# A change to a kernel

A Trainium2 kernel in Tile for eight cores. Each change is traced through the code before it is run; then its result is given, and at the end why.

## The inputs

From the reference program:

~~~python
D_MODEL = 1024
BATCH = 1
SEQ = 512
DEPTH = 2
CHUNK = 64
D_MIX = D_MODEL
GM_WIDTH = D_MIX // 2
GM_HEADS = 8
GM_HEAD_DIM = GM_WIDTH // GM_HEADS
GM_BLOCK = 128
SB_WIDTH = D_MIX - GM_WIDTH
SB_HEADS = 8
SB_HEAD_DIM = SB_WIDTH // SB_HEADS
SB_BLOCK = 128
IN_COLS = 2 * GM_WIDTH + 3 * SB_WIDTH
PEER_HEADS = 8
PEER_QUERY_DIM = 256
PEER_HALF = PEER_QUERY_DIM // 2
N_KEYS = 128
N_EXPERTS = N_KEYS * N_KEYS
PEER_TOPK = 16
PEER_BLOCK = 128
ADA_SCALE = 0.5
EPS = 1e-6
kernel_name = "hybrid_gmlp_stickbreaking_peer_adaln"
_drawn_inputs = setup_float32
def setup_float32(seed: int = 0) -> dict:
    key = jax.random.key(0)
    ks = jax.random.split(key, 20)
    f32 = jnp.float32
    nrm = lambda k, shape, s: jax.random.normal(k, shape, f32) * s
    L, D = DEPTH, D_MODEL
    return {
        "x": nrm(ks[0], (BATCH, SEQ, D), 1.0),
        "c": nrm(ks[1], (BATCH, D), 1.0),
        "ada_w": nrm(ks[2], (L, D, 6 * D), ADA_SCALE * D ** -0.5),
        "ada_b": nrm(ks[3], (L, 6 * D), 0.02),
        "norm_mix": 1.0 + nrm(ks[4], (L, D), 0.05),
        "norm_ffn": 1.0 + nrm(ks[5], (L, D), 0.05),
        "w_in": nrm(ks[6], (L, D, IN_COLS), D ** -0.5),
        "gm_ws": nrm(ks[7], (L, GM_HEADS, GM_BLOCK, GM_BLOCK), GM_BLOCK ** -0.5),
        "gm_bs": 1.0 + nrm(ks[8], (L, GM_HEADS, GM_BLOCK), 0.1),
        "gm_vnorm": 1.0 + nrm(ks[9], (L, GM_WIDTH), 0.05),
        "out_norm_a": 1.0 + nrm(ks[10], (L, GM_WIDTH), 0.05),
        "out_norm_b": 1.0 + nrm(ks[11], (L, SB_WIDTH), 0.05),
        "w_out": nrm(ks[12], (L, D_MIX, D), D_MIX ** -0.5),
        "peer_wq": nrm(ks[13], (L, D, PEER_HEADS * PEER_QUERY_DIM), D ** -0.5),
        "peer_k1": nrm(ks[14], (L, N_KEYS, PEER_HALF), PEER_HALF ** -0.5),
        "peer_k2": nrm(ks[15], (L, N_KEYS, PEER_HALF), PEER_HALF ** -0.5),
        "peer_u": nrm(ks[16], (L, N_EXPERTS, D), D ** -0.5),
        "peer_v": nrm(ks[17], (L, N_EXPERTS, D), PEER_HEADS ** -0.5),
        "final_norm": 1.0 + nrm(ks[18], (D,), 0.05),
    }
def setup_float32(seed=0):
    import zlib
    import numpy as np
    out = dict(_drawn_inputs(seed))
    spreads = {}
    factors = {'norm_ffn': 2.988, 'gm_vnorm': 4.664, 'out_norm_a': 3.31, 'out_norm_b': 3.27}
    for name, (base, spread) in spreads.items():
        noise = np.random.default_rng([zlib.crc32(name.encode()), seed]).standard_normal(out[name].shape)
        drawn = base * np.exp(spread * noise) if base else spread * noise
        out[name] = __import__('jax').numpy.asarray(drawn.astype(out[name].dtype))
    for name, factor in factors.items():
        out[name] = (out[name] * factor).astype(out[name].dtype)
    return out
def setup_inputs():
    return {k: jnp.asarray(v).astype(jnp.bfloat16) for k, v in setup_float32(0).items()}
~~~

## The kernel

This version passes the check below. Parts that the changes do not touch are left out, as marked.

~~~python
import heapq
import itertools
import concourse.bass as bass
from concourse import mybir
f32, bf, i32, u16 = mybir.dt.float32, mybir.dt.bfloat16, mybir.dt.int32, mybir.dt.uint16
AF = mybir.ActivationFunctionType
ALU = mybir.AluOpType
AX = mybir.AxisListType
W8 = ("core_a", "core_b", "hbm")
EPS = 1e-6
GROUPS = [list(range(8))]
L, D, NT = 2, 1024, 4
SKEW = 4.0
UX = 10
D0, D1, D2 = 3, 2, 1
PU0 = 15
PU1 = 15
HW = ("op", {"G": 1.11})
NACT, NEF, NEM, NGR = 3, 3, 2, 2
AHEAD = 3
RAW = 1
VWAIT = 11
NUN = 4
ADAEFF = 1.2
WARM = 65
UFIRST = True
D3 = 3
VW = 4
CP = ((0, 10, 20, 30), (40, 50, 60, 70))
VP = ((0, 10, 20, 30), (40, 50, 60, 70))
UP = ((0, 10, 20, 30), (40, 50, 60, 70))
def input_shard_spec():
    return {
        "gm_ws": (None, W8, None, None),
        "gm_bs": (None, W8, None),
        "gm_vnorm": (None, W8),
        "peer_wq": (None, None, W8),
        "peer_u": (None, W8, None),
        "peer_v": (None, W8, None),
    }
class Plan:
    LAT = 0.16
    def __init__(self, res):
        self.now, self.seq = 0.0, itertools.count()
        self.time, self.free_at, self.ready = [], {}, []
        self.res, self.blocked, self.events, self.waiters = dict(res), {}, set(), {}
    def spawn(self, gen, prio, at=None, pending=None):
        heapq.heappush(self.time, (self.now if at is None else at, next(self.seq), gen, prio, pending))
    def set(self, ev):
        self.events.add(ev)
        for gen, prio in self.waiters.pop(ev, []):
            self.spawn(gen, prio)
    def step(self, gen, prio, pending):
        while True:
            try:
                cmd, arg = pending or next(gen)
            except StopIteration:
                return
            pending = None
            if cmd == "op":
                self.ready.append((prio, next(self.seq), arg, gen))
                return
            if cmd == "wait":
                self.spawn(gen, prio, self.now + arg)
                return
            if cmd == "prio":
                prio = arg
            elif cmd == "get":
                if self.res[arg] > 0:
                    self.res[arg] -= 1
                else:
                    heapq.heappush(self.blocked.setdefault(arg, []), (prio, next(self.seq), gen))
                    return
            elif cmd == "put":
                if self.blocked.get(arg):
                    p, _, g = heapq.heappop(self.blocked[arg])
                    self.spawn(g, p)
                else:
                    self.res[arg] += 1
            elif cmd == "ev" and arg not in self.events:
                self.waiters.setdefault(arg, []).append((gen, prio))
                return
    def run(self):
        while self.time or self.ready:
            granted = True
            while granted:
                granted = False
                self.ready.sort(key=lambda r: r[:2])
                for n, (prio, _, opts, gen) in enumerate(self.ready):
                    free = [(c, e) for e, c in opts.items() if self.free_at.get(e, 0.0) <= self.now + 1e-9]
                    if free:
                        cost, eng = min(free, key=lambda f: (f[1] != "A", f))
                        del self.ready[n]
                        self.free_at[eng] = self.now + cost
                        heapq.heappush(self.time, (self.now + cost, next(self.seq), None, prio, None))
                        self.grant(gen, prio, eng, cost)
                        granted = True
                        break
            if not self.time:
                assert not self.ready
                break
            t, _, gen, prio, pending = heapq.heappop(self.time)
            self.now = max(self.now, t)
            if gen is not None:
                self.step(gen, prio, pending)
        assert not self.waiters and not any(self.blocked.values()), (self.waiters, self.blocked)
    def grant(self, gen, prio, eng, cost):
        try:
            nxt = gen.send(eng)
        except StopIteration:
            return
        self.spawn(gen, prio, self.now + cost + self.LAT, nxt)
def V(c):
    return "op", {"V": c}
def A(c):
    return "op", {"A": c}
def P(c):
    return "op", {"P": c}
def G(c):
    return "op", {"G": c}
def X(v, a):
    return "op", {"V": v, "A": a}
def VG(v, g):
    return "op", {"V": v, "G": g}
def GET(t):
    return "get", t
def PUT(t):
    return "put", t
def WAIT(d):
    return "wait", d
def EV(e):
    return "ev", e
def kernel(tc, ins, outs):
# ... lines 134 to 136 left out
    pid = sync.partition_id()
    plan = Plan({"pm": 4, "pu": 2, "pv": 2, "un": NUN, "ef": NEF, "em": NEM, "act": NACT, "gr": NGR, "DMA": 1,
                 "en": 1, "stick": 1, "mix": 2, "topk": 1, "gs": 1, "norm": 3, "pb": 2, "om": 1, "prm": 2})
    def cprio(l, j):
        return CP[l][j]
    with tc.sbuf_pool(name="const", bufs=1) as cp, \
# ... lines 143 to 145 left out
        def psum(shape, dt, tag, name):
            return pp.tile(shape, dt, tag=tag, bufs={"pu": 2, "pv": 2, "pm": 4}[tag], name=name)
        def pm(shape, dt=f32, name="pm"):
            return psum(shape, dt, "pm", name)
        warm = cp.tile([128, 1], f32, name="warm")
        vec.memset(warm[:], 0.0)
        act.activation(warm[:], warm[:], AF.Gelu_apprx_tanh)
        vrow = cp.tile([128, 128], bf, name="vrow")
# ... lines 154 to 156 left out
        def late_vectors():
            sync.dma_start(out=vrow2[0:16, :], in_=ins["norm_ffn"].rearrange("l (k p) -> (l k) p", p=128))
            sync.dma_start(out=vrow2[16:18, 0:64], in_=ins["out_norm_a"].rearrange("l (r c) -> r l c", c=64)[bass.ds(pid, 1), :, :])
            sync.dma_start(out=vrow2[16:18, 64:128], in_=ins["out_norm_b"].rearrange("l (r c) -> r l c", c=64)[bass.ds(pid, 1), :, :])
            sync.dma_start(out=vrow2[18:20, :], in_=ins["gm_bs"].rearrange("l h p -> (l h) p"))
            sync.dma_start(out=vrow2[20:28, :], in_=ins["final_norm"].rearrange("(k p) -> k p", p=128))
        vrow2 = cp.tile([64, 128], bf, name="vrow2")
        vec.memset(vrow2[:], 0.0)
        xin = wk.tile([128, 1024], bf, tag="un", bufs=NUN, name="xin")[0:64, 0:D]
        xsrc = ins["x"][0].rearrange("(j c i) d -> c j i d", j=4, c=8)
        def load_x():
            sync.dma_start(out=xin, in_=xsrc[bass.ds(pid, 1), :, :, :])
            sync.dma_start(out=vrow[8:20, :], in_=ins["ada_b"].rearrange("l (i r p) -> r (l i) p", r=8, p=128)[bass.ds(pid, 1), :, :])
        onesf = cp.tile([128, 128], f32, name="onesf")
        vec.memset(onesf[:], 1.0)
        identf = cp.tile([128, 128], f32, name="identf")
        pool_e.affine_select(out=identf[:], in_=onesf[:], pattern=[[-1, 128]], compare_op=ALU.is_equal,
                             fill=0.0, base=0, channel_multiplier=1)
        ident = cp.tile([128, 128], bf, name="ident")
        vec.tensor_copy(ident[:], identf[:])
        ones = cp.tile([128, 128], bf, name="ones")
        vec.memset(ones[:], 1.0)
        iota = cp.tile([128, 128], bf, name="iota")
        pool_e.iota(iota[:], pattern=[[1, 128]], base=0, channel_multiplier=0, allow_small_or_imprecise_dtypes=True)
        iota4 = cp.tile([128, 128, 4], bf, name="iota4")
        vec.tensor_copy(iota4[:], iota[:].unsqueeze(2).to_broadcast([128, 128, 4]))
        zer = cp.tile([128, 128], f32, name="zer")
        vec.memset(zer[:], 0.0)
        masknf = wk.tile([128, 128], f32, tag="h1", bufs=3, name="masknf")
        pool_e.affine_select(out=masknf[:], in_=zer[:], pattern=[[-1, 128]], compare_op=ALU.is_gt,
                             fill=-1e30, base=0, channel_multiplier=1)
        mhalf = cp.tile([128, 2], f32, name="mhalf")
        vec.memset(mhalf[:], -0.5)
        maskn = cp.tile([128, 128], bf, name="maskn")
        vec.tensor_copy(maskn[:], masknf[:])
        self32 = cp.tile([128, 16], f32, name="self32")
        vec.tensor_reduce(out=self32[:], in_=identf[:].rearrange("p (r i) -> p i r", i=16), axis=AX.X, op=ALU.add)
        sel = cp.tile([128, 16], bf, name="sel")
        vec.tensor_copy(sel[:], self32[:])
        issued = []
        def load(parts, depth, eff=1.0):
            yield GET("DMA")
            for nbytes, emit in parts:
                ins_ = emit()
                if ins_ is not None:
                    issued.append(ins_.ins)
                    if len(issued) > depth:
                        tc.add_manual_dep(issued[-1], issued[-1 - depth].name,
                                          mybir.DependencyInfo(mybir.DependencyClass.Sync, mybir.DependencyReason.DATA),
                                          reason="short DMA queues")
                dt = nbytes / 330e3 * eff
                yield WAIT(max(dt + 0.05, (dt + 2.0) / depth))
            yield PUT("DMA")
        adaw, w_in, w_out, wq, kT, wsT, vg = ({} for _ in range(7))
        uT, vt = {}, {}
        def load_ada(l, depth, parts):
            src = ins["ada_w"][l].rearrange("(k p) (i r c) -> r i p k c", p=128, i=6, r=8)
            for t in parts:
                a = wp.tile([128, 2, 8, 128], bf, tag=f"vt{4 * l + t}", bufs=1, name=f"adaw{l}_{t}")
                adaw[l, t] = a
                yield from load([(128 * 2048, lambda z=z: sync.dma_start(
                    out=a[:, z, :, :], in_=src[bass.ds(pid, 1), 2 * t + z, :, :, :])) for z in range(2)], depth, ADAEFF)
            if parts[0] == 0:
                plan.spawn(modulation(l, 0, 2), (0 if l == 0 else 500), plan.now + 2.0)
            if parts[-1] == 2:
                plan.spawn(modulation(l, 2, 6), (5 if l == 0 else 500), plan.now + 2.0)
        def load_in(l, depth):
            w = wp.tile([128, 8, 320], bf, tag="w_in", bufs=1, name=f"w_in{l}")
            src = ins["w_in"][l].rearrange("(k p) (g h c) -> g p k h c", p=128, g=5, h=8)
            for slot, g in enumerate((0, 1, 4, 2, 3)):
                if l == 0 and slot == 2:
                    yield EV(("sent", 0, 0))
                    yield WAIT(0.3)
                yield from load([(128 * 8 * 128, lambda: sync.dma_start(
                    out=w[:, :, slot * 64:slot * 64 + 64], in_=src[g, :, :, bass.ds(pid, 1), :]))], depth, 1.8)
            w_in[l] = w
            def small():
                vg[l] = wp.tile([128, 64], bf, tag="vg", bufs=2, name=f"vg{l}")
                sync.dma_start(out=vg[l][:], in_=ins["gm_vnorm"][l:l + 1, :].to_broadcast([128, 64]))
                wsr = wk.tile([128, 128], bf, tag="wsr", bufs=2, name=f"wsr{l}")
                sync.dma_start(out=wsr[:], in_=ins["gm_ws"][l, 0])
                plan.spawn(ws_transpose(l, wsr), 20, plan.now + 2.5)
            yield from load([(128 * 3 * 128, small)], depth)
        def ws_transpose(l, wsr):
            yield GET("pm")
            yield P(0.07)
            p = pm([128, 128], bf, "wsp")
            pe.transpose(p[:], wsr[:], ident[:])
            yield V(0.2)
            t = wp.tile([128, 128], bf, tag="wsT", bufs=2, name=f"wsT{l}")
            vec.tensor_copy(t[:], p[:])
            vec.memset(t[64:128, 0:64], 0.0)
            wsT[l] = t
            yield PUT("pm")
            plan.set(("mixw", l))
        def load_out(l, depth):
            wo = wp.tile([128, 1024], bf, tag="w_out", bufs=1, name=f"w_out{l}")
            so = ins["w_out"][l].rearrange("(ab r c) d -> ab r c d", ab=2, c=64)
            def emit():
                sync.dma_start(out=wo[0:64, :], in_=so[0, bass.ds(pid, 1), :, :])
                return sync.dma_start(out=wo[64:128, :], in_=so[1, bass.ds(pid, 1), :, :])
            yield from load([(128 * 2048, emit)], depth)
            w_out[l] = wo
            yield WAIT(2.0)
            plan.set(("w_out", l))
        def load_keys(l, depth):
            wq[l] = wp.tile([128, 8, 256], bf, tag="wq", bufs=1, name=f"wq{l}")
            src = ins["peer_wq"][l].rearrange("(k p) c -> p k c", p=128)
            yield from load([(128 * 2048, lambda z=z: sync.dma_start(out=wq[l][:, 4 * z:4 * z + 4, :], in_=src[:, 4 * z:4 * z + 4, :]))
                             for z in range(2)], depth)
            kr = []
            def emit2():
                for h, nm in enumerate(("peer_k1", "peer_k2")):
                    kr.append(wk.tile([128, 128], bf, tag="wsr", bufs=2, name=f"kr{l}{h}"))
                    sync.dma_start(out=kr[h][:], in_=ins[nm][l])
            yield from load([(128 * 512, emit2)], depth)
            plan.spawn(key_transpose(l, kr), 20, plan.now + 2.0)
        def key_transpose(l, kr):
            yield GET("pm")
            yield P(0.15)
            p = pm([128, 2, 128], bf, "wsp")
            for h in range(2):
                pe.transpose(p[:, h, :], kr[h][:], ident[:])
            yield X(0.25, 0.27)
            kT[l] = wp.tile([128, 2, 128], bf, tag="kT", bufs=2, name=f"kT{l}")
            vec.tensor_copy(kT[l][:], p[:])
            yield PUT("pm")
            plan.set(("keyw", l))
        def load_u(l, prio, depth, part):
            src = ins["peer_u"][l].rearrange("(e p) d -> p e d", p=128)
            for e in part:
                yield GET("un")
                un = wk.tile([128, 1024], bf, tag="un", bufs=NUN, name=f"un{l}_{e}")
                yield from load([(128 * 2048, lambda: sync.dma_start(out=un[:], in_=src[:, e, :]))], depth)
                plan.spawn(u_transpose(l, e, un, prio), prio, plan.now + 2.0)
        def u_transpose(l, e, un, prio):
            if l > 0 and e >= UX:
                yield EV(("u_free", l - 1, e))
            yield GET("pu")
            p = None
            for kk in range(2):
                yield P(0.27)
                if p is None:
                    p = psum([128, 8, 128], bf, "pu", "up")
                for k in range(4 * kk, 4 * kk + 4):
                    pe.transpose(p[:, k, :], un[:, 128 * k:128 * k + 128], ident[:])
            yield PUT("un")
            eng = yield X(0.6, 0.9)
            t = wp.tile([128, 8, 128], bf, tag=f"uT{e + 16 * (l > 0 and e < UX)}", bufs=1, name=f"uT{l}_{e}")
            (vec.tensor_copy if eng == "V" else act.copy)(t[:], p[:])
            uT[l, e] = t
            yield PUT("pu")
            plan.set(("uT", l, e))
        def load_v(l, depth, part=range(8)):
            src = ins["peer_v"][l].rearrange("(e p) d -> p e d", p=128)
            for e2 in part:
                if l > 0:
                    yield EV(("v_free", l - 1, e2))
                else:
                    yield EV(("ada", 0 if e2 < 4 else 1))
                t = wp.tile([128, 2, 1024], bf, tag=f"vt{e2}", bufs=1, name=f"vt{l}_{e2}")
                vt[l, e2] = t
                yield from load([(128 * 2048, lambda z=z: sync.dma_start(out=t[:, z, :], in_=src[:, 2 * e2 + z, :]))
                                 for z in range(2)], depth)
                plan.spawn(later(2.0, ("vt", l, e2)), 0)
        uses = {}
        def used(ev, n=NT):
            uses[ev] = uses.get(ev, 0) + 1
            if uses[ev] == n:
                plan.set(ev)
        def later(d, ev):
            yield WAIT(d)
            plan.set(ev)
        queued, triggers = [], []
        def behind(ins_, other):
            tc.add_manual_dep(ins_, other.name, mybir.DependencyInfo(mybir.DependencyClass.NoSync, mybir.DependencyReason.DATA),
                              reason="Pool's order")
        def in_order(bi):
            if queued:
                behind(bi.ins, queued[-1])
            queued.append(bi.ins)
        def exchange(dst, src, stream, **pat):
            with tc.collective(replica_groups=GROUPS, shared_outs=[dst], sems=1, stream=stream) as cc:
                (recv,) = cc.sems
                inc = cc.remote_dma_broadcast_einops(dst, src, remote_sem=recv, **pat)
                if len(triggers) >= AHEAD:
                    for signal in cc.barrier_signals[:1]:
                        behind(signal, triggers[-AHEAD])
                in_order(cc.triggers[-1])
                triggers.append(cc.triggers[-1].ins)
                cc.wait_inc(recv, inc, acquire=[dst])
        vcol = cp.tile([128, 64], f32, name="vcol")
        cact = cp.tile([128, 8], bf, name="cact")
        xt = [cp.tile([128, 8, 16], f32, name=f"x{j}") for j in range(NT)]
        mods = {}
        def vectors():
            yield WAIT(4.2)
            yield GET("pm")
            yield P(0.07)
            pvv = pm([128, 64], bf, "pvv")
            pe.transpose(pvv[:], vrow[0:64, :], ident[0:64, 0:64])
# ... lines 358 to 361 left out
            th = cp.tile([128, 8], f32, name="silu_t")
            act.activation(th[:], vcol[:, 0:8], AF.Tanh, scale=0.5)
            yield V(0.08)
            sil = cp.tile([128, 8], f32, name="sil")
            vec.scalar_tensor_tensor(sil[:], th[:], 1.0, vcol[:, 0:8], ALU.add, ALU.mult)
            yield V(0.08)
            vec.tensor_scalar(cact[:], sil[:], 0.5, None, ALU.mult)
            yield WAIT(0.0)
            plan.set("vec")
        def vectors2():
            yield WAIT(2.0)
            yield GET("pm")
            yield P(0.07)
            pvv = pm([128, 64], bf, "pvv")
            pe.transpose(pvv[:], vrow2[:], ident[0:64, 0:64])
            yield V(0.2)
            vec.tensor_copy(vcol[:, 36:64], pvv[:, 0:28])
            yield PUT("pm")
            plan.set("vec2")
        def tokens():
            yield WAIT(3.2)
            yield GET("pm")
            yield P(0.3)
# ... lines 385 to 387 left out
            for j in range(NT):
                yield V(0.2)
                vec.tensor_copy(xt[j][:], p[:, :, 16 * j:16 * j + 16])
                yield WAIT(0.0)
                plan.set(("x", j))
            yield PUT("pm")
        def modulation(l, i0, i1):
            yield EV("vec")
            n = i1 - i0
            yield GET("pm")
            yield P(8 * n * 0.03)
            p = pm([128, 8], f32, "pmod")
            for i in range(i0, i1):
                for k in range(8):
                    pe.matmul(p[:, i - i0:i - i0 + 1], lhsT=adaw[l, i // 2][:, i % 2, k, :],
                              rhs=cact[:, k:k + 1], start=(k == 0), stop=(k == 7))
            yield V(0.1)
            m = wk.tile([128, 4], f32, tag="msend", bufs=2, name=f"msend{l}_{i0}")
            vec.tensor_add(m[:, 0:n], p[:, 0:n], vcol[:, 8 + 6 * l + i0:8 + 6 * l + i1])
            yield PUT("pm")
            if i1 == 6:
                plan.set(("ada", l))
            me = cp.tile([128, 8, n], f32, name=f"mod{l}_{i0}")
            exchange(me[:], m[:, 0:n], "mod", repeat="R p f -> S p R f")
            plan.set(("sent", l, i0))
            yield WAIT(3.0 if l == 0 else 10.0)
            if i0 == 0:
                yield V(0.2)
                a1 = cp.tile([128, 8], f32, name=f"a1_{l}")
                vec.scalar_tensor_tensor(a1[:], me[:, :, 1], 1.0, vcol[:, 20 + 8 * l:28 + 8 * l], ALU.add, ALU.mult)
                mods[l] = dict(b1=me[:, :, 0], a1=a1[:])
                yield WAIT(0.0)
                plan.set(("mod", l))
            else:
                yield EV("vec2")
                yield EV(("mod", l))
                yield V(0.1)
                a2 = cp.tile([128, 8], f32, name=f"a2_{l}")
                vec.scalar_tensor_tensor(a2[:], me[:, :, 2], 1.0, vcol[:, 36 + 8 * l:44 + 8 * l], ALU.add, ALU.mult)
                mods[l].update(g1=me[:, :, 0], b2=me[:, :, 1], a2=a2[:], g2=me[:, :, 3])
                yield WAIT(0.0)
                plan.set(("mod2", l))
        def bc_k(ap, n):
            return ap.unsqueeze(1).to_broadcast([ap.shape[0], n, ap.shape[1]])
        def bc_in(ap, n):
            return ap.unsqueeze(2).to_broadcast([ap.shape[0], ap.shape[1], n])
        def rsqrt(ss, n, shape, nm, tag):
            yield V(0.08)
            x1 = wk.tile(shape, f32, tag="rs_x" + tag, bufs=3, name=f"rsx_{nm}")
            vec.tensor_scalar(x1[:], ss, 1.0 / n, EPS, ALU.mult, ALU.add)
            yield G(0.34 + 0.165 * shape[1])
            y = wk.tile(shape, f32, tag="rs_y" + tag, bufs=3, name=f"rsy_{nm}")
            in_order(pool_e.tensor_tensor(y[:], x1[:], mhalf[0:shape[0], 0:shape[1]], ALU.pow))
            return y[:]
        def spread(r, m, nm):
            yield G(0.3 * m)
            dg = wk.tile([16, m, 16], f32, tag=f"dg{m}", bufs=3, name=f"dg_{nm}")
            for i in range(m):
                in_order(pool_e.tensor_scalar(dg[:, i, :], identf[0:16, 0:16], r[:, i:i + 1], None, ALU.mult))
            yield GET("pm")
            yield P(0.12)
            p = pm([128, m, 16], f32, "prow")
            pe.matmul(p[:], lhsT=onesf[0:16, :], rhs=dg[:], start=True, stop=True)
            return p
        def rstd(src, n, nm):
            yield GET("norm")
            yield A(0.2)
            sq = wk.tile([128, 8, 16], bf, tag="xsq", bufs=3, name=f"xsq_{nm}")
# ... lines 456 to 464 left out
        def norm_h(l, j, a, b, tag):
            nm = f"{tag}{l}_{j}"
            h = wk.tile([128, 8, 16], bf, tag="h", bufs=3, name=f"h_{nm}")
            if a is not None:
                xa = wk.tile([128, 8, 16], f32, tag="h1", bufs=3, name=f"h1_{nm}")
# ... lines 470 to 478 left out
            else:
                h2 = wk.tile([128, 8, 16], f32, tag="h2", bufs=3, name=f"h2_{nm}")
# ... lines 481 to 487 left out
        def put_pm():
            yield PUT("pm")
        def scale_x(j, xa, a, done):
            yield V(0.2)
            vec.tensor_mul(xa[:], xt[j][:], bc_in(a, 16))
            yield WAIT(0.0)
            plan.set(done)
        def norm_ag(l, j, a, b, tag):
            nm = f"{tag}{l}_{j}"
            h = yield from norm_h(l, j, a, b, tag)
            yield GET("e" + tag)
            e = wk.tile([128, 8, 8, 16], bf, tag="e" + tag, bufs={"m": NEM, "f": NEF}[tag], name=f"e_{nm}")
            exchange(e[:], h[:], "ag" + tag + str(j % 2), repeat="R p k i -> S p R k i")
            yield WAIT(2.7)
            yield PUT("norm")
            return e
        def resid(j, p, g, nm, k0=0, k1=8):
            yield V(0.07 + 0.058 * (k1 - k0))
            t = wk.tile([128, 8, 16], f32, tag="res2", bufs=2, name=f"res_{nm}")
            vec.tensor_mul(t[:, k0:k1, :], p, bc_in(g[:, k0:k1], 16))
            vec.tensor_add(xt[j][:, k0:k1, :], xt[j][:, k0:k1, :], t[:, k0:k1, :])
        kT_s, sv_s = {}, {}
        def stick(l, j, hk, y, done):
            nm = f"{l}_{j}"
            if l not in kT_s:
                kT_s[l] = wk.tile([64, 512], bf, tag="kTs", bufs=2, name=f"kTs{l}")
# ... lines 514 to 521 left out
            qT = wk.tile([64, 128], bf, tag="qT", bufs=2, name=f"qT{nm}")
# ... lines 523 to 538 left out
            tht = wk.tile([128, 512], f32, tag="tht", bufs=1, name=f"tht{nm}")
# ... lines 540 to 542 left out
            keep = wk.tile([128, 512], f32, tag="keep", bufs=1, name=f"keep{nm}")
            if eng == "V":
                vec.tensor_scalar(keep[:, 0:Wd], tht[:, 0:Wd], -0.5, 0.5, ALU.mult, ALU.add)
            else:
                act.activation(keep[:, 0:Wd], tht[:, 0:Wd], AF.Copy, bias=0.5, scale=-0.5)
            cum = wk.tile([128, 516], f32, tag="cum", bufs=1, name=f"cum{nm}")
# ... lines 549 to 553 left out
            aw = wk.tile([128, 512], bf, tag="aw", bufs=2, name=f"aw{nm}")
# ... lines 555 to 561 left out
            aT = wk.tile([128, 512], bf, tag="aT", bufs=2, name=f"aT{nm}")
# ... lines 563 to 572 left out
            eng = yield X(0.13, 0.1)
            (vec.tensor_copy if eng == "V" else act.copy)(y[:, 64:128], pyb[:])
            yield PUT("pm")
            plan.set(done)
        def put_en(ev):
            yield EV(ev)
            yield PUT("en")
        def modulate(en, e, k, m, done):
            eng = yield X(0.26, 0.39)
            dst, src = en[:, k, :].rearrange("p (r i) -> p r i", i=16), e[:, :, k, :]
            if eng == "V":
                vec.tensor_scalar(dst, src, m["a1"][:, k:k + 1], m["b1"][:, k:k + 1], ALU.mult, ALU.add)
            else:
                act.activation(dst, src, AF.Identity, scale=m["a1"][:, k:k + 1], bias=m["b1"][:, k:k + 1])
            yield WAIT(0.0)
            plan.set(done)
        def half_ss(y, ss, ab, done):
            yield A(0.24)
            junk = wk.tile([128, 64], bf, tag="junk2", bufs=3, name="junk_y")
            act.activation(junk[:], y[:, 64 * ab:64 * ab + 64], AF.Square,
                           accum_out=ss[:, ab:ab + 1])
            plan.set(done)
        def mixer(l, j):
# ... lines 596 to 598 left out
            if raw:
                e = yield from norm_ag(l, j, None, None, "m")
                yield EV(("mod", l))
            else:
                yield EV(("mod", l))
                e = yield from norm_ag(l, j, mods[l]["a1"], mods[l]["b1"], "m")
# ... lines 605 to 607 left out
            y = wk.tile([128, 128], bf, tag="y", bufs=2, name=f"y{nm}")
            ss = wk.tile([128, 2], f32, tag="ss", bufs=2, name=f"ss{nm}")
# ... lines 610 to 613 left out
            en = wk.tile([128, 8, 128], bf, tag="en", bufs=1, name=f"en{nm}")
            if raw:
# ... lines 616 to 619 left out
                plan.spawn(stick(l, j, lambda k: en[:, k, :], y, ("stick", l, j)), n)
            else:
                eng = yield X(0.34, 0.95)
                (vec.tensor_copy if eng == "V" else act.copy)(
                    en[:].rearrange("p k (r i) -> p k r i", i=16), e[:].rearrange("p r k i -> p k r i"))
            yield GET("pm")
            yield P(0.8)
            puv = pm([128, 192], f32, "puv")
            for k in range(8):
                pe.matmul(puv[:], lhsT=en[:, k, :], rhs=w[:, k, 0:192], start=(k == 0), stop=(k == 7))
            used(("w_in_free", l), 2 * NT)
            if raw:
                plan.spawn(put_en(("k", l, j)), 0)
            else:
                yield PUT("en")
            yield A(0.16)
            guv = wk.tile([128, 128], f32, tag="guv", bufs=2, name=f"guv{nm}")
            act.activation(guv[:], puv[:, 0:128], AF.Gelu_apprx_tanh)
            yield V(0.13)
            sv = wk.tile([128, 64], bf, tag="sv", bufs=8, name=f"sv{nm}")
            vec.tensor_scalar(sv[:], puv[:, 128:192], 0.5, None, ALU.mult)
            sv_s[l, j] = sv
            yield PUT("pm")
            plan.set(("sv", l, j))
            yield A(0.24)
            junk = wk.tile([128, 64], f32, tag="junk", bufs=2, name=f"junk{nm}")
            ssv = wk.tile([128, 1], f32, tag="ssv", bufs=2, name=f"ssv{nm}")
            act.activation(junk[:], guv[:, 64:128], AF.Square, accum_out=ssv[:])
            rv = yield from rsqrt(ssv[:], 64, [128, 1], "v" + nm, "v")
            yield V(0.2)
            vh = wk.tile([128, 64], bf, tag="vh", bufs=2, name=f"vh{nm}")
            vec.scalar_tensor_tensor(vh[:], guv[:, 64:128], rv, vg[l][:], ALU.mult, ALU.mult)
            yield GET("pm")
            yield P(0.04)
            pz = pm([128, 64], f32, "pz")
            pe.matmul(pz[:], lhsT=wsT[l][:], rhs=vh[:], start=True, stop=True)
            yield V(0.2)
            vec.scalar_tensor_tensor(y[:, 0:64], pz[:], vcol[:, 54 + l:55 + l], guv[:, 0:64], ALU.add, ALU.mult)
            yield PUT("pm")
            plan.spawn(half_ss(y, ss, 0, ("ssa", l, j)), n)
            yield EV(("stick", l, j))
            plan.spawn(half_ss(y, ss, 1, ("ssb", l, j)), n)
            yield PUT("em")
            yield EV(("ssb", l, j))
            yield EV(("ssa", l, j))
            ssr = wk.tile([128, 8, 2], f32, tag="ssr", bufs=2, name=f"ssr{nm}")
            exchange(ssr[:], ss[:], "ss" + str(j % 2), repeat="R p f -> S p R f")
            yield WAIT(2.2)
            yield V(0.1)
            sst = wk.tile([128, 2], f32, tag="sst", bufs=2, name=f"sst{nm}")
            vec.tensor_reduce(out=sst[:], in_=ssr[:].rearrange("p r f -> p f r"), axis=AX.X, op=ALU.add)
            ry = yield from rsqrt(sst[:], 512, [128, 2], "y" + nm, "y")
            yield V(0.3)
            yn = wk.tile([128, 128], bf, tag="yn", bufs=2, name=f"yn{nm}")
            for ab in range(2):
                vec.tensor_scalar(yn[:, 64 * ab:64 * ab + 64], y[:, 64 * ab:64 * ab + 64], ry[:, ab:ab + 1], None, ALU.mult)
            yield GET("pm")
            yield P(0.07)
            py = pm([128, 128], bf, "py")
            pe.transpose(py[:], yn[:], ident[:])
            yield A(0.26)
            yT = wk.tile([128, 128], bf, tag="yT", bufs=2, name=f"yT{nm}")
            act.mul(yT[:], py[:], vcol[:, 52 + l:53 + l])
            yield PUT("pm")
            yield EV(("w_out", l))
            yield GET("om")
            om = wk.tile([128, 1024], bf, tag="om", bufs=1, name=f"om{nm}")
            for h in range(2):
                plan.spawn(out_part(l, yT, om, h, ("om", l, j, h)), n)
            for h in range(2):
                yield EV(("om", l, j, h))
            yield PUT("mix")
            yield GET("prm")
            prm = wk.tile([128, 1024], bf, tag="prm", bufs=2, name=f"prm{nm}")
            exchange(prm[:], om[:], "y" + str(j % 2), rearrange="R (S i) f -> S (R i) f")
            yield WAIT(2.9)
            yield PUT("om")
            yield GET("pm")
# ... lines 698 to 705 left out
        def out_part(l, yT, om, h, done):
            yield GET("pm")
            yield P(0.27)
            p = pm([128, 512], f32, "pop")
            pe.matmul(p[:], lhsT=yT[:], rhs=w_out[l][:, 512 * h:512 * h + 512], start=True, stop=True)
            used(("w_out_free", l), 2 * NT)
            eng = yield X(0.6, 0.48)
            (vec.tensor_copy if eng == "V" else act.copy)(om[:, 512 * h:512 * h + 512], p[:])
            yield PUT("pm")
            plan.set(done)
        def gate(l, j, e):
# ... lines 717 to 728 left out
            qs = wk.tile([128, 2, 128], bf, tag="qs", bufs=2, name=f"qs{nm}")
# ... lines 730 to 739 left out
            s = wk.tile([128, 2, 128], f32, tag="s", bufs=2, name=f"s{nm}")
            act.copy(s[:], psc[:])
            yield PUT("pm")
            vv = wk.tile([128, 2, 16], f32, tag="vv", bufs=2, name=f"vv{nm}")
            ii = wk.tile([128, 2, 16], u16, tag="ii", bufs=2, name=f"ii{nm}")
            s2 = wk.tile([128, 2, 128], f32, tag="s2", bufs=1, name=f"s2{nm}")
            yield V(0.42)
            for h in range(2):
                vec.max(vv[:, h, 0:8], s[:, h, :])
            yield V(0.82)
            for h in range(2):
# ... lines 751 to 754 left out
            for h in range(2):
                vec.max(vv[:, h, 8:16], s2[:, h, :])
            yield V(0.42)
            for h in range(2):
                vec.max_index(ii[:, h, 8:16], vv[:, h, 8:16], s2[:, h, :])
            yield V(0.42)
            cand = wk.tile([128, 16, 16], f32, tag="cand", bufs=1, name=f"cand{nm}")
            vec.tensor_add(cand[:], bc_in(vv[:, 0, :], 16), bc_k(vv[:, 1, :], 16))
            iib = wk.tile([128, 2, 16], bf, tag="iib", bufs=2, name=f"iib{nm}")
            vec.tensor_copy(iib[:], ii[:])
            cflat = cand[:].rearrange("p a b -> p (a b)")
            tv = wk.tile([128, 16], f32, tag="tv", bufs=2, name=f"tv{nm}")
            tp = wk.tile([128, 16], u16, tag="tp", bufs=2, name=f"tp{nm}")
            c2 = wk.tile([128, 256], f32, tag="c2", bufs=1, name=f"c2{nm}")
            yield V(0.34)
            vec.max(tv[:, 0:8], cflat)
            yield V(0.68)
            vec.match_replace(c2[:], tv[:, 0:8], cflat, -3.0e38)
            vec.max_index(tp[:, 0:8], tv[:, 0:8], cflat)
            yield V(0.34)
            vec.max(tv[:, 8:16], c2[:])
            yield V(0.48)
            vec.max_index(tp[:, 8:16], tv[:, 8:16], c2[:])
            dd = wk.tile([128, 16], f32, tag="dd", bufs=2, name=f"dd{nm}")
            vec.tensor_scalar(dd[:], tv[:], tv[:, 0:1], None, ALU.subtract)
            trip = wk.tile([128, 3, 16], bf, tag="trip", bufs=2, name=f"trip{nm}")
            plan.spawn(softmax(l, j, dd, trip), cprio(l, j), plan.now + 0.6)
            yield V(0.15)
            ab = wk.tile([128, 2, 16], u16, tag="ab", bufs=2, name=f"ab{nm}")
# ... lines 784 to 786 left out
            abf = wk.tile([128, 2, 16], bf, tag="abf", bufs=2, name=f"abf{nm}")
            vec.tensor_copy(abf[:], ab[:])
            eq = wk.tile([128, 2, 16, 16], bf, tag="eq", bufs=1, name=f"eq{nm}")
            pr = wk.tile([128, 2, 16, 16], bf, tag="pr", bufs=1, name=f"pr{nm}")
# ... lines 791 to 806 left out
            ts = wk.tile([16, 3, 128], bf, tag="ts", bufs=2, name=f"ts{nm}")
            act.copy(ts[:], pt[:])
            prr = wk.tile([128, 3, 16], bf, tag="prr", bufs=2, name=f"prr{nm}")
            exchange(prr[:], ts[:].rearrange("k q (s i) -> k q s i", i=16), "x" + str(j % 2), rearrange="R k q S i -> S (R k) q i")
            yield PUT("pm")
            yield WAIT(1.9)
            yield PUT("topk")
            yield GET("gs")
            gs = wk.tile([128, 8, 16, 16], bf, tag="gs", bufs=1, name=f"gs{nm}")
            done = []
            for q in range(4):
                oa = wk.tile([128, 128, 4], bf, tag="oa", bufs=2, name=f"oa{nm}{q}")
                ob = wk.tile([128, 128, 4], bf, tag="ob", bufs=2, name=f"ob{nm}{q}")
                tok = slice(4 * q, 4 * q + 4)
                yield V(0.335)
                vec.tensor_tensor(oa[:], iota4[:], bc_k(prr[:, 0, tok], 128), ALU.is_equal)
                plan.spawn(hot_weigh(oa, prr[:, 2, tok], ("oa", l, j, q)), cprio(l, j), plan.now + 0.4)
                yield V(0.335)
                vec.tensor_tensor(ob[:], iota4[:], bc_k(prr[:, 1, tok], 128), ALU.is_equal)
                plan.spawn(gate_rows(l, j, oa, ob, gs, q, ("g", l, j, q)), cprio(l, j), plan.now + 0.5)
            for q in range(4):
                yield EV(("g", l, j, q))
            yield GET("gr")
            gr = wk.tile([128, 8, 16, 16], bf, tag="gr", bufs=NGR, name=f"gr{nm}")
            exchange(gr[:], gs[:], "g" + str(j % 2), rearrange="R p S e i -> S p R e i")
            yield WAIT(3.2)
            yield PUT("gs")
            return gr
        def softmax(l, j, dd, trip):
            nm = f"{l}_{j}"
            yield A(0.11)
            tt = wk.tile([128, 16], f32, tag="tt", bufs=2, name=f"tt{nm}")
            act.activation(tt[:], dd[:], AF.Tanh, scale=0.5)
            yield V(0.08)
            den = wk.tile([128, 16], f32, tag="den", bufs=2, name=f"den{nm}")
            vec.tensor_scalar(den[:], tt[:], -1.0, 1.0, ALU.mult, ALU.add)
            yield V(0.17)
            rden = wk.tile([128, 16], f32, tag="rden", bufs=2, name=f"rden{nm}")
            vec.reciprocal(rden[:], den[:])
            yield V(0.09)
            ex = wk.tile([128, 16], f32, tag="ex", bufs=2, name=f"ex{nm}")
            se = wk.tile([128, 1], f32, tag="se", bufs=2, name=f"se{nm}")
            vec.scalar_tensor_tensor(ex[:], tt[:], 1.0, rden[:], ALU.add, ALU.mult, accum_out=se[:])
            yield V(0.08)
            rs = wk.tile([128, 1], f32, tag="rs", bufs=2, name=f"rs{nm}")
            vec.reciprocal(rs[:], se[:])
            yield V(0.14)
            vec.tensor_scalar(trip[:, 2, :], ex[:], rs[:], None, ALU.mult)
            yield WAIT(0.0)
            plan.set(("smax", l, j))
        def hot_weigh(oa, g, done):
            eng = yield HW
            if eng == "V":
                vec.tensor_mul(oa[:], oa[:], bc_k(g, 128))
            else:
                in_order(pool_e.tensor_mul(oa[:], oa[:], bc_k(g, 128)))
            yield WAIT(0.0)
            plan.set(done)
        def gate_rows(l, j, oa, ob, gs, q, done):
            yield EV(("oa", l, j, q))
            yield GET("pm")
            yield P(0.28)
            pg = pm([128, 4, 128], f32, "pg")
            for z in range(4):
                pe.matmul(pg[:, z, :], lhsT=ob[:, :, z], rhs=oa[:, :, z], start=True, stop=True)
            eng = yield X(0.6, 0.48)
            dst = gs[:, :, :, 4 * q:4 * q + 4].rearrange("p s e z -> p z (s e)")
            (vec.tensor_copy if eng == "V" else act.copy)(dst, pg[:])
            yield PUT("pm")
            plan.set(done)
        ats = {}
        def experts_in(l, j, e):
            yield GET("act")
            at = wk.tile([128, 16, 128], bf, tag="act", bufs=NACT, name=f"act{l}_{j}")
# ... lines 881 to 900 left out
        def experts_out(l, j, gr):
# ... lines 902 to 908 left out
            pb = wk.tile([128, 1024], bf, tag="pb", bufs=2, name=f"pb{nm}")
# ... lines 910 to 912 left out
            pr = wk.tile([128, 1024], bf, tag="prs", bufs=2, name=f"prs{nm}")
# ... lines 914 to 924 left out
            exchange(pr[:], pb[:], "p" + str(j % 2), rearrange="R (S i) f -> S (R i) f")
            yield WAIT(2.7)
            yield GET("pm")
            yield P(0.24)
# ... lines 929 to 934 left out
        def add_half(l, j, h, pb, pr):
# ... lines 936 to 938 left out
            exchange(pr[:, 512 * h:512 * h + 512], pb[:, 512 * h:512 * h + 512], "p" + str(h), rearrange="R (S i) f -> S (R i) f")
            yield WAIT(2.5)
            yield GET("pm")
            yield P(0.12)
# ... lines 943 to 948 left out
        def weigh(l, j, at, gr):
            for q in range(4):
                yield V(0.34)
                sl = at[:, 4 * q:4 * q + 4, :].rearrange("p e (r i) -> p e r i", i=16)
                vec.tensor_mul(sl, sl, gr[:, :, 4 * q:4 * q + 4, :].rearrange("p r e i -> p e r i"))
                yield WAIT(0.0)
                plan.set(("wa", l, j, q))
            yield PUT("gr")
        def half(l, j, h, at, pb):
            for q in range(4):
                yield EV(("wa", l, j, q))
            for e2 in range(VW):
                yield EV(("vt", l, e2))
            last = l == L - 1 and j == NT - 1
            if last and h:
# ... lines 964 to 966 left out
            for q in range(4):
                yield EV(("wa", l, j, q))
                for e2 in (2 * q, 2 * q + 1):
                    yield EV(("vt", l, e2))
                    yield P(0.53)
                    if p is None:
                        p = psum([128, 512], f32, "pv", "pv")
                    for e in (2 * e2, 2 * e2 + 1):
                        pe.matmul(p[:], lhsT=at[:, e, :], rhs=vt[l, e2][:, e % 2, 512 * h:512 * h + 512],
                                  start=(e == 0), stop=(e == 15))
                    if h == 1:
                        used(("v_free", l, e2))
            if last:
                plan.set(("pv", h))
            eng = yield X(0.6, 0.48)
            (vec.tensor_copy if eng == "V" else act.copy)(pb[:, 512 * h:512 * h + 512], p[:])
            yield PUT("pv")
            plan.set(("pb", l, j, h))
        od = out[0].rearrange("(j r i) d -> j (r i) d", j=4, r=8)
        def token_rstd(j):
            yield A(0.2)
            sq = wk.tile([128, 8, 16], bf, tag="xsq", bufs=3, name=f"xsq_m{L}_{j}")
# ... lines 989 to 999 left out
        def final(j):
# ... lines 1001 to 1003 left out
            h = wk.tile([128, 8, 16], bf, tag="h", bufs=3, name=f"h_m{L}_{j}")
            vec.tensor_mul(h[:], xt[j][:], bc_in(vcol[:, 56:64], 16))
            yield EV(("ss", j))
            fo = wk.tile([16, 8, 128], bf, tag="fo", bufs=1, name=f"fo{j}")
# ... lines 1008 to 1012 left out
            fa = wk.tile([128, D], bf, tag="prs", bufs=2, name=f"fa{j}")
            exchange(fa[:], fo[:].rearrange("p k c -> p (k c)"), "agm" + str(j % 2), repeat="R i f -> S (R i) f")
            yield WAIT(2.7)
            sync.dma_start(out=od[j], in_=fa[:])
            yield WAIT(2.0)
        def final_half(j, z, h, fo):
            yield GET("pm")
# ... lines 1020 to 1027 left out
            if eng == "V":
                vec.tensor_scalar(fo[:, 4 * z:4 * z + 4, :], p[:], fr[j], None, ALU.mult)
            else:
                act.mul(fo[:, 4 * z:4 * z + 4, :], p[:], fr[j])
            yield PUT("pm")
            plan.set(("fo", j, z))
        def chain(j):
            yield EV(("x", j))
            for l in range(L):
                n = l * NT + j
                yield "prio", cprio(l, j)
                yield from mixer(l, j)
                yield EV(("mod2", l))
                e = yield from norm_ag(l, j, mods[l]["a2"], mods[l]["b2"], "f")
                plan.spawn(experts_in(l, j, e), 1000 + UP[l][j])
                gr = yield from gate(l, j, e)
                yield from experts_out(l, j, gr)
            yield from final(j)
        def loads():
# ... lines 1047 to 1049 left out
            yield from load_in(0, 5)
            yield from load_ada(0, D0, (1, 2))
            yield from load([(16384, late_vectors)], D0)
            plan.spawn(loads_u0(), 0 if UFIRST else 2)
            yield WAIT(0.01)
            plan.spawn(vectors2(), 5)
            yield from load_out(0, D0)
            yield from load_keys(0, D0)
            if VWAIT:
                yield EV(("uT", 0, VWAIT))
            yield from load_v(0, D1, range(4))
            yield from load_ada(1, D1, (0, 1, 2))
            yield from load_v(0, D1, range(4, 8))
            plan.spawn(loads_u1(), 0)
            yield EV(("w_in_free", 0))
            yield from load_in(1, D1)
            yield EV(("w_out_free", 0))
            yield from load_out(1, D1)
        def loads_u0():
            yield from load_u(0, PU0, D0, range(16))
            yield from load_u(1, PU1, D0, range(UX))
        def loads_u1():
            yield from load_u(1, 1000, D2, range(UX, 16))
        def loads_k1():
            yield EV(("wq_free", 0))
            yield from load_keys(1, D2)
        def loads_v1():
            yield EV(("v_free", 0, 0))
            yield from load_v(1, D3)
        def keep_warm(t, until):
            yield GET("pv")
            if not until():
                d = psum([128, 512], f32, "pv", f"warm{t}")
                plan.spawn(warm_part(d, until, ("warm", t, 0)), 10 ** 6)
                plan.spawn(warm_part(d, until, ("warm", t, 1)), 10 ** 6, plan.now + 0.2)
                for h in range(2):
                    yield EV(("warm", t, h))
            yield PUT("pv")
        def warm_part(d, until, done):
            while not until():
                yield P(0.12)
                n = 128 if plan.now < 15.0 else 192
                pe.matmul(d[:, 0:n], lhsT=ones[:], rhs=iota4[:, 0:n // 4, :].rearrange("p a b -> p (a b)"), start=True, stop=True)
            plan.set(done)
        if WARM:
            plan.spawn(keep_warm(0, lambda: plan.now > WARM), 0, 1.0)
        plan.spawn(vectors(), 0)
        plan.spawn(loads(), 1)
# ... lines 1098 to 1101 left out
        with tc.manual_schedule(engines={mybir.EngineType.PE, mybir.EngineType.Activation, mybir.EngineType.DVE, mybir.EngineType.SP}):
            plan.run()
        print("planned", plan.now)
~~~

## The check

Each version is built for the chip and then run in the instruction-level simulator with its race detector on. The run must end, and the outputs must be finite and agree with the reference within bounds. A version can fail by a data race, a semaphore race, a deadlock, NaN or inf, wrong values, a read of memory that it has not written, or a refusal by the build. The simulator fills memory that was never written with NaN and refuses most reads of bytes that still belong to an earlier tile. Tile gives a tile its slot at its first write; tiles of one tag take their slots in the order in which the code first writes them, while other ready work may be reordered; a deadlock over slots is found when the kernel is built.

## Change 1, to the kernel above

~~~diff
--- before.py
+++ after.py
@@ -12,16 +12,17 @@
 L, D, NT = 2, 1024, 4
 SKEW = 4.0
 UX = 10
-D0, D1, D2 = 3, 2, 1
-PU0 = 15
-PU1 = 15
+D0, D1, D2 = 4, 3, 1
+PU0 = 5
+PU1 = 5
 HW = ("op", {"G": 1.11})
 NACT, NEF, NEM, NGR = 3, 3, 2, 2
 AHEAD = 3
 RAW = 1
-VWAIT = 11
+VWAIT = 8
 NUN = 4
-ADAEFF = 1.2
+ADAEFF = 1.85
+LATD = 2.9
 WARM = 65
 UFIRST = True
 D3 = 3
@@ -205,7 +206,7 @@
                                           mybir.DependencyInfo(mybir.DependencyClass.Sync, mybir.DependencyReason.DATA),
                                           reason="short DMA queues")
                 dt = nbytes / 330e3 * eff
-                yield WAIT(max(dt + 0.05, (dt + 2.0) / depth))
+                yield WAIT(max(dt + 0.1, (dt + 2.3) / depth))
             yield PUT("DMA")
         adaw, w_in, w_out, wq, kT, wsT, vg = ({} for _ in range(7))
         uT, vt = {}, {}
@@ -219,7 +220,7 @@
             if parts[0] == 0:
                 plan.spawn(modulation(l, 0, 2), (0 if l == 0 else 500), plan.now + 2.0)
             if parts[-1] == 2:
-                plan.spawn(modulation(l, 2, 6), (5 if l == 0 else 500), plan.now + 2.0)
+                plan.spawn(modulation(l, 2, 6), (5 if l == 0 else 500), plan.now + LATD)
         def load_in(l, depth):
             w = wp.tile([128, 8, 320], bf, tag="w_in", bufs=1, name=f"w_in{l}")
             src = ins["w_in"][l].rearrange("(k p) (g h c) -> g p k h c", p=128, g=5, h=8)
@@ -270,7 +271,7 @@
                     kr.append(wk.tile([128, 128], bf, tag="wsr", bufs=2, name=f"kr{l}{h}"))
                     sync.dma_start(out=kr[h][:], in_=ins[nm][l])
             yield from load([(128 * 512, emit2)], depth)
-            plan.spawn(key_transpose(l, kr), 20, plan.now + 2.0)
+            plan.spawn(key_transpose(l, kr), 20, plan.now + LATD)
         def key_transpose(l, kr):
             yield GET("pm")
             yield P(0.15)
@@ -288,7 +289,7 @@
                 yield GET("un")
                 un = wk.tile([128, 1024], bf, tag="un", bufs=NUN, name=f"un{l}_{e}")
                 yield from load([(128 * 2048, lambda: sync.dma_start(out=un[:], in_=src[:, e, :]))], depth)
-                plan.spawn(u_transpose(l, e, un, prio), prio, plan.now + 2.0)
+                plan.spawn(u_transpose(l, e, un, prio), prio, plan.now + LATD)
         def u_transpose(l, e, un, prio):
             if l > 0 and e >= UX:
                 yield EV(("u_free", l - 1, e))
@@ -318,7 +319,7 @@
                 vt[l, e2] = t
                 yield from load([(128 * 2048, lambda z=z: sync.dma_start(out=t[:, z, :], in_=src[:, 2 * e2 + z, :]))
                                  for z in range(2)], depth)
-                plan.spawn(later(2.0, ("vt", l, e2)), 0)
+                plan.spawn(later(LATD, ("vt", l, e2)), 0)
         uses = {}
         def used(ev, n=NT):
             uses[ev] = uses.get(ev, 0) + 1
@@ -653,6 +654,7 @@
             yield P(0.04)
             pz = pm([128, 64], f32, "pz")
             pe.matmul(pz[:], lhsT=wsT[l][:], rhs=vh[:], start=True, stop=True)
+            yield EV("vec2")
             yield V(0.2)
             vec.scalar_tensor_tensor(y[:, 0:64], pz[:], vcol[:, 54 + l:55 + l], guv[:, 0:64], ALU.add, ALU.mult)
             yield PUT("pm")
~~~

### Trace

1. The hunks, in order.
   - Constants: D0 3→4, D1 2→3, PU0/PU1 15→5, VWAIT 11→8, ADAEFF 1.2→1.85, new `LATD = 2.9`. No tile shape, tag or bufs count changes.
   - `load`: the planner's wait becomes `max(dt + 0.1, (dt + 2.3) / depth)`.
   - `load_ada`, `load_keys`, `load_u`, `load_v`: the delays of `modulation(l, 2, 6)`, `key_transpose`, `u_transpose` and the `("vt", l, e2)` event go from 2.0 to LATD. Tags met include vt*, wsr, un, uT*.
   - `mixer`: `yield EV("vec2")` between the `pz` matmul and the DVE read of `vcol[:, 54 + l:55 + l]`, while one `pm` PSUM tile is held.

2. What the numbers mean to the machine. `Plan.run` works on the host and fixes the emission order; `WAIT` emits no instruction. Tile derives waits from accesses, so, as long as each writer is emitted before its reader, an early or late guess by the planner costs time and not order. What can break is emission order: a read emitted before its writer, a planner stall (the assertion ending `run`), or a slot wait on an access emitted later.

3. The DMA chain. Each load whose emit returns an instruction appends to `issued`; if `len(issued) > depth`, a Sync dependency goes to `issued[-1 - depth]`. At depth 4 the fifth entry waits on the first, the sixth on the second. Where depth drops from 4 to 1, the new entry waits on its direct predecessor. Every edge points to an earlier DMA on the same SP queue, so these edges form no cycle. The Trainium skill's DMA page says that DMAs on one queue do not complete in order; a lost dependency would matter if readers leaned on it, but readers of `un`, `vt` and `wq` are ordered by Tile's tracking of the tile. `late_vectors` and `small` return None and stay out of `issued`, so the index never meets None.

4. Who writes `vcol` column 54 + l before the moved read? `late_vectors` puts `gm_bs` in rows 18:20 of `vrow2`; `vectors2` copies `pvv[:, 0:28]` into `vcol[:, 36:64]`; row 18 lands at 54. The old code had no wait here. New times: each of the four ada loads of parts (1, 2) has dt = 262144/330e3·1.85 = 1.47, giving max(1.57, 0.94) = 1.57, so about 6.3 against about 4.0 before. `vectors2` therefore comes later, and a mixer could emit its read first. The new EV forces the copy to be emitted earlier. The read of `vcol[:, 52 + l:53 + l]` for `yT` follows in the same generator. Column 36 + 8l in `modulation` already waits for "vec2". Column 56 on is read in `final`, after mixers. Columns 20 to 35 are outside this copy and their writer lies in the part-left-out `vectors`, untouched. The read is covered.

5. Can the wait stall the planner? The mixer holds one `pm` of 4 while waiting, and `vectors2` needs `GET("pm")`. Mixers past `norm_ag` hold "em", which has NEM = 2, and `PUT("em")` comes after `pz`; so at most two `pm` units are parked. Two remain for `vectors2`, `modulation`, `ws_transpose` and `stick`. Does any of these park on vec2 with `pm` held? `modulation` does `PUT("pm")` before its `EV("vec2")`. The printed parts of `stick` never wait for vec2; its left-out lines are untouched.

6. Does "vec2" itself depend on a mixer? The spawn of `vectors2` comes after `load_in(0, 5)`, `load_ada(0, D0, (1, 2))` and late_vectors. The only event among them is `EV(("sent", 0, 0))`, set by `modulation(0, 0, 2)`, which waits for "vec" and `pm`. "DMA" is not held across that wait, since `load` puts it back. No mixer is in the chain.

7. PSUM slots while `pz` is parked. `pm` has bufs 4 and the planner admits 4 holders, so when `vectors2` emits `pvv`, at most three other `pm` tiles lack their last emitted access. Tile's slots come from a free pool, so the fourth slot can serve repeatedly while `pz` keeps its own. A strict ring would be dangerous here, but nothing printed makes it one. Banks add up to pu 2 + pv 2 + pm 4 = 8, as before.

8. `un` slots. `load_u` gets "un" first; with 4 permits plus `xin` in the same tag, the fourth `un` tile takes the slot of `xin`. Its read is in `tokens`, which waits 3.2, while `loads_u0` starts after `load_in(0)` and about 6 units of ada loads. `u_transpose` for l = 0 needs only "pu", then puts "un". For l = 1, e < 10 goes to tags uT16..uT25, no event needed.

9. Can `loads_u1` starve layer 0 of `un`? Its transposes e = 10..13 can hold all four permits until `("u_free", 0, e)`, which depends on layer 0 having been used. VWAIT 8 makes the v loads begin earlier, with e = 9..15 possibly pending. Before `loads_u1` come 4 + 3 + 4 double loads. Each `load` returns "DMA", and in the heap `loads_u0` (prio 0) beats `loads` (prio 1). So at least one u load fits per double load when a permit is free; seven are needed and eleven gaps exist, each about 2 to 3 units against a permit cycle of roughly 4 for four permits. Layer 0 is complete before `loads_u1` competes.

10. `vt` tags, bufs 1. adaw0 uses vt0..2 and adaw1 uses vt4..6. `load_v(0)` awaits `("ada", 0)` or `("ada", 1)`, set after the matmuls that read them; layer 1 awaits `("v_free", 0, e2)`. These are events and do not depend on LATD. `uT` reuse for e >= 10 is gated likewise by u_free.

11. `wsr`, bufs 2: wsr0, kr00, kr01, wsr1, kr10, kr11. Could kr01 be emitted before the wsr0 transpose? `ws_transpose(0)` comes 2.5 after `load_in(0)`, and kr01 follows 6.3 of ada, late vectors, w_out and two wq loads. kr11 may be emitted shortly before wsr1's transpose; SP would then wait on PE. For a cycle, PE would need an earlier-emitted op fed by a DMA behind kr11, and such transposes come LATD after their load, later than before. No cycle shows.

12. Priorities. PU 5 puts u transposes ahead of mixers at 10 and up; each emits 0.27 of PE work twice, so mixers proceed. Exchanges use the same plan on every core, since `pid` only enters addresses, so trigger order matches across cores. Arithmetic is unchanged.

13. Weighing. No fault was found. The riskiest access is the read of `vcol[:, 54 + l]`, now that ADAEFF delays `vectors2`; `yield EV("vec2")` closes it, and the two-permit limit of "em" keeps the wait from stalling. Some doubt stays with slot order in the reshuffled emission. The forecast is a pass.

Verdict before the run: it passes the check (chance of passing: 83 in 100).

### Result

The version passed the check.

## Why change 1 passed

A near version read memory that it had not written, or went out of bounds:

~~~text
concourse.bass_interp.WorkerFailure: Worker process crashed during simulation: 1 (exit code 1), 4 (exit code 1), 5 (exit code 1), 6 (exit code 1), 8 (exit code 1)
Worker 1 raised RuntimeError: Attempt to read data for sbuf tensor vcol_144 (id: 22) accessed memory that's uninitialized
(The other workers' errors are in this exception's `raised`, and on stderr.)
~~~

From that version to this one:

~~~diff
--- before.py
+++ after.py
@@ -655,4 +655,5 @@
             pz = pm([128, 64], f32, "pz")
             pe.matmul(pz[:], lhsT=wsT[l][:], rhs=vh[:], start=True, stop=True)
+            yield EV("vec2")
             yield V(0.2)
             vec.scalar_tensor_tensor(y[:, 0:64], pz[:], vcol[:, 54 + l:55 + l], guv[:, 0:64], ALU.add, ALU.mult)
~~~

The fragile place is the mixer's gate, `vec.scalar_tensor_tensor(y[:, 0:64], pz[:], vcol[:, 54 + l:55 + l], ...)`. Column 54 + l has one writer: `vectors2`, with `vec.tensor_copy(vcol[:, 36:64], pvv[:, 0:28])`, fed by `gm_bs` rows 18:20 of `vrow2`. `vcol` is one `cp` tile, already partly written by `vectors`, so a read of column 54 emitted before that copy has no earlier writer to wait for.

The rule comes from the code: under `tc.manual_schedule` the planner's order is the emission order on DVE, and here an event makes the mixer follow `vectors2` whatever the planned times. `vectors2` is spawned after the ada loads of parts (1, 2), which `ADAEFF` 1.85 and the new `load` wait push later. `yield EV("vec2")` parks the mixer until `plan.set("vec2")`, which follows the copy.

The near version differs by that one line alone, and its run read uninitialized `vcol_144`. The message names the tile, not the column or instruction; but the one line that differs guards only the bias read above and, later in the same generator, the `vcol[:, 52 + l:53 + l]` read, and the bias read comes first. In the older kernel no event stood there; the earlier planned time of `vectors2` protected it.

Waiting with a `pm` permit does not stall the plan: "em" admits two mixers, and "pm" has four permits.

On a chip. No chip run of this version is shown, and a pass in the simulator leaves that open.

The trace in hindsight. The forecast was right, and step 4 decided it: it found the moved read, its writer and the event; the near run bears out that the read could come first.

Step 8's "e < 10 goes to tags uT16..uT25, no event needed" holds: e + 16 for e = 0..9 gives 16..25, and the event is asked for only where e >= UX. Step 4's 262144/330e3·1.85 = 1.47 and its total of about 6.3 also recount. Step 7's eight banks hold.

Steps 9 and 11 rest on estimated planner times, step 7 on an unprinted slot allocator, and step 5 on left-out lines of `stick`; the pass settles that these made no build deadlock or planner stall here.

Step 10's "do not depend on LATD" is too strong: part 0 of `adaw` is read in `modulation(l, 0, 2)`, while `("ada", l)` is set in `modulation(l, 2, 6)`, so for layer 1 their order rests on the spawn delays 2.0 and LATD; as LATD is the larger, the order holds.

To carry over. When changed planner delays or load costs move a late writer of part of a shared constant tile, list every reader of those columns and check that an event, not the planned time, puts each after the write.
